# A change to a kernel

A Trainium2 kernel in raw Bass. Each change is traced through the code before it is run; then its result is given, and at the end why.

## The inputs

From the reference program:

~~~python
D_MODEL = 1024
BATCH = 1
SEQ = 256
DEPTH = 1
CHUNK = 64
CONV_WIDTH = 1024
CONV_K = 3
SSM_WIDTH = 512
SSM_GROUP = 16
SSM_GROUPS = SSM_WIDTH // SSM_GROUP
SSM_STATE = 64
DT_MIN = 1e-3
DT_MAX = 1e-1
N_BRANCHES = 2
IN_COLS = 3 * CONV_WIDTH + SSM_WIDTH + N_BRANCHES * D_MODEL
N_EXPERT_GROUPS = 4
EXPERTS_PER_GROUP = 8
N_EXPERTS = N_EXPERT_GROUPS * EXPERTS_PER_GROUP
EXPERT_FF = 512
TOP_K_INNER = 2
EPS = 1e-6
kernel_name = "hybrid_conv_s5_hiermoe_block"
_drawn_inputs = setup_inputs
def setup_inputs(seed: int = 0) -> dict:
    key = jax.random.key(seed)
    ks = jax.random.split(key, 24)
    f32 = jnp.float32
    nrm = lambda k, shape, scale: jax.random.normal(k, shape, f32) * scale
    L_, D = DEPTH, D_MODEL
    G, N, H = SSM_GROUPS, SSM_STATE, SSM_GROUP
    return {
        "x": nrm(ks[0], (BATCH, SEQ, D), 1.0),
        "norm_mix": 1.0 + nrm(ks[1], (L_, D), 0.01),
        "w_in": nrm(ks[2], (L_, D, IN_COLS), D ** -0.5),
        "conv_w": nrm(ks[3], (L_, CONV_K, 1, CONV_WIDTH), CONV_K ** -0.5),
        "conv_b": nrm(ks[4], (L_, CONV_WIDTH), 0.01),
        "w_conv_out": nrm(ks[5], (L_, CONV_WIDTH, D), CONV_WIDTH ** -0.5),
        "ssm_a_re": -0.5 + nrm(ks[6], (L_, G, N), 0.01),
        "ssm_a_im": jnp.pi * jnp.arange(N, dtype=f32)[None, None, :] + nrm(ks[7], (L_, G, N), 0.01),
        "ssm_log_dt": jax.random.uniform(ks[8], (L_, G), f32, math.log(DT_MIN), math.log(DT_MAX)),
        "ssm_b_re": nrm(ks[9], (L_, G, N, H), (2 * H) ** -0.5),
        "ssm_b_im": nrm(ks[10], (L_, G, N, H), (2 * H) ** -0.5),
        "ssm_c_re": nrm(ks[11], (L_, G, H, N), (2 * N) ** -0.5),
        "ssm_c_im": nrm(ks[12], (L_, G, H, N), (2 * N) ** -0.5),
        "ssm_d": nrm(ks[13], (L_, SSM_WIDTH), 1.0),
        "w_glu_a": nrm(ks[14], (L_, SSM_WIDTH, D), SSM_WIDTH ** -0.5),
        "w_glu_b": nrm(ks[15], (L_, SSM_WIDTH, D), SSM_WIDTH ** -0.5),
        "gate_bias": nrm(ks[16], (L_, N_BRANCHES, D), 0.01),
        "w_o": nrm(ks[17], (L_, D, D), D ** -0.5),
        "norm_ffn": 1.0 + nrm(ks[18], (L_, D), 0.01),
        "w_route_group": nrm(ks[19], (L_, D, N_EXPERT_GROUPS), D ** -0.5),
        "b_route_group": nrm(ks[20], (L_, N_EXPERT_GROUPS), 0.01),
        "w_route_expert": nrm(ks[21], (L_, D, N_EXPERTS), D ** -0.5),
        "b_route_expert": nrm(ks[22], (L_, N_EXPERTS), 0.01),
        "w_gate": nrm(jax.random.fold_in(ks[23], 0), (L_, N_EXPERTS, D, EXPERT_FF), D ** -0.5),
        "w_up": nrm(jax.random.fold_in(ks[23], 1), (L_, N_EXPERTS, D, EXPERT_FF), D ** -0.5),
        "w_down": nrm(jax.random.fold_in(ks[23], 2), (L_, N_EXPERTS, EXPERT_FF, D), EXPERT_FF ** -0.5),
        "norm_final": 1.0 + nrm(jax.random.fold_in(ks[23], 3), (D,), 0.01),
    }
def setup_inputs(seed=0):
    import zlib
    import numpy as np
    out = dict(_drawn_inputs(seed))
    spreads = {}
    factors = {'conv_b': 3.541,
     'ssm_a_re': 64.0,
     'ssm_log_dt': 16.452,
     'ssm_b_re': 25.32,
     'ssm_b_im': 17.075,
     'ssm_c_im': 12.059,
     'gate_bias': 8.0,
     'norm_ffn': 2.712,
     'b_route_group': 3.612,
     'b_route_expert': 8.0,
     'norm_final': 34.49,
     'ssm_a_im': 4.196,
     'ssm_c_re': 8.0}
    for name, (base, spread) in spreads.items():
        noise = np.random.default_rng([zlib.crc32(name.encode()), seed]).standard_normal(out[name].shape)
        drawn = base * np.exp(spread * noise) if base else spread * noise
        out[name] = __import__('jax').numpy.asarray(drawn.astype(out[name].dtype))
    for name, factor in factors.items():
        out[name] = (out[name] * factor).astype(out[name].dtype)
    return out
~~~

## The kernel

This version passes the check below. Parts that the changes do not touch are left out, as marked.

~~~python
from contextlib import ExitStack
import concourse.bass as bass
from concourse import mybir
D = 1024
T = 256
P = 128
KD = D // P
TB = T // P
SSM = 512
YB = SSM // P
GROUPS, STATE, GH = 32, 64, 16
ST = GROUPS * STATE // P
NEG, EG, NE = 4, 8, 32
FF = 512
KF = FF // P
EPS = 1e-6
UNIT = 4096
RING = 8
MIX_UNITS = 17
SLOTS = 32
PACK = P // SLOTS
PACKS = NE // PACK
PACK_UNITS = 12
ROUND_UNITS = PACKS * PACK_UNITS
BODY_PACKS = 2
BODY_UNITS = BODY_PACKS * PACK_UNITS
BODIES = PACKS // BODY_PACKS
ROUNDS = T // SLOTS
UNSELECTED = 1.0e4
TWO_PI = 6.283185307179586
PI_HI, PI_MID = 6.28125, 0.0019350051879882812
PI_LO = TWO_PI - PI_HI - PI_MID
ROUNDER = 12582912.0
PI_CLAMP = 3.1415925
EULER = 2.718281828459045
MASKED = -1.0e30
R_GMIX, R_CONVW, R_CONVB, R_GATEB, R_SSMD, R_ARE, R_AIM, N_ROWS = 0, 8, 32, 40, 56, 60, 76, 92
EVEN_BANKS, ODD_BANKS = (0, 1, 4, 5), (2, 3, 6, 7)
N_MAIN = 48
S5_LAG = 2
def mixer_schedule():
    order, step = [], 0
    for g in range(N_MAIN):
        order.append(("main", g))
        if g >= 4 and g % 2 == 0 and step < ST + S5_LAG:
            order.append(("s5", step))
            step += 1
    while step < ST + S5_LAG:
        order.append(("s5", step))
        step += 1
    return order
def block_kernel(nc, x_in, norm_mix, w_in, conv_w, conv_b, w_conv_out, a_re, a_im, log_dt, b_re, b_im,
# ... lines 53 to 57 left out
    ALU = mybir.AluOpType
    ACT = mybir.ActivationFunctionType
    AX = mybir.AxisListType
    SCHEDULE = mixer_schedule()
    ctx = ExitStack()
    with ctx:
        def sb(name, shape, dt=f32):
            return ctx.enter_context(nc.sbuf_tensor(name, shape, dt))
        def sem(name):
            return ctx.enter_context(nc.semaphore(name))
        ring = sb("ring", [P, RING, UNIT])
        hT = sb("hT", [P, KD, T])
        rows = sb("rows", [N_ROWS, P])
        cols = sb("cols", [P, 128])
        logdt_row = sb("logdt_row", [1, GROUPS])
        ident = sb("ident", [P, P])
        ones = sb("ones", [P, P])
        s5c = sb("s5c", [P, 16, ST])
        dt_t = sb("dt_t", [P, ST])
        eul = sb("eul", [P, ST])
        par_i = sb("par_i", [P, 1], i32)
        par = sb("par", [P, 2])
        sprod = sb("sprod", [P, 2, 2, T])
        lowT = sb("lowT", [P, 2, ST, 16])
        highT = sb("highT", [P, 2, ST, 16])
        ptmp = sb("ptmp", [P, 2, ST, 8])
        xs = sb("xs", [P, 2, T])
        v_sb = sb("v_sb", [P, 2, T + 2])
        ct = sb("ct", [P, 2, T])
        gate = sb("gate", [P, 2, T])
        stat = sb("stat", [P, 12])
        halfneg = sb("halfneg", [P, 2])
        wr = sb("wr", [P, KD, NEG + NE])
        br = sb("br", [P, NEG + NE])
        rs = sb("rs", [P, 16, TB])
        iota = sb("iota", [P, NE])
        slot_no = sb("slot_no", [P, SLOTS])
        member = sb("member", [P, TB, NE], bf16)
        upper16 = sb("upper16", [P, P], bf16)
        ones16 = sb("ones16", [P, P], bf16)
        cnt_f = sb("cnt_f", [P, 1])
        most = sb("most", [P, 1], i32)
        def region(name, n):
            flat = sb(name, [P, n])
            def view(at, *shape):
                size = 1
                for d in shape:
                    size *= d
                assert at + size <= n
                names = "abcd"[:len(shape)]
                form = f"p ({' '.join(names)}) -> p {' '.join(names)}"
                return flat[:, at:at + size].rearrange(form, **dict(zip(names, shape)))
            return view
        x_region = region("x_region", TB * D)
        x_sb = x_region(0, TB, D)
        rtmp = x_region(0, 4, T)
        turned = x_region(4 * T, 2, 2, T)
        h2_region = region("h2_region", TB * D)
        zb = h2_region(0, 2, ST, 2 * GH)
        zc = h2_region(D, 2, YB, 2, STATE)
        s_sb = h2_region(0, 4, 2, T)
        h2 = h2_region(0, TB, KD, P)
        m_region = region("m_region", KD * T)
        xn = m_region(0, TB, D)
        mixed = m_region(0, KD, T)
        y_sb = m_region(0, D)
        actT = m_region(D, KF, P)
        z_region = region("z_region", KD * T)
        bld = z_region(0, 2, ST, GH)
        btmp = z_region(512, 4, ST, GH)
        cld = z_region(1536, 2, YB, STATE)
        z_sb = z_region(0, KD, T)
        xT = z_region(0, KD, P)
        silu = z_region(1024, FF)
        act_sb = z_region(1536, KF, P)
        u_region = region("u_region", D)
        uT = u_region(0, YB, T)
        g_ffn = u_region(0, D)
        y_region = region("y_region", D)
        yT = y_region(0, YB, T)
        g_fin = y_region(0, D)
        bt_region = region("bt_region", YB * 2 * P)
        BT = bt_region(0, YB, 2, P)
        rt = bt_region(0, TB, 12, NE)
        ct_region = region("ct_region", 2 * YB * P)
        CT = ct_region(0, 2, YB, P)
        sel = ct_region(0, TB, PACK, SLOTS)
        wsel = ct_region(256, TB, PACK, SLOTS)
        weight = ct_region(576, TB, NE)
        rank = ct_region(640, TB, NE)
        wselT = ct_region(704, TB, P)
        rot_region = region("rot_region", UNIT)
        rot = rot_region(0, 2, 2, 4, T)
        extra = rot_region(0, UNIT)
        bank = [ctx.enter_context(nc.psum_tensor(f"bank{i}", [P, 512], f32)) for i in range(8)]
        loaded = [sem(f"loaded{i}") for i in range(RING)]
        extra_in = sem("extra_in")
        units_used = sem("units_used")
        x_in_s = [sem(f"x_in{i}") for i in range(TB)]
        rows_in = sem("rows_in")
        b_in = sem("b_in")
        c_in = sem("c_in")
        route_in = sem("route_in")
        ffn_in = sem("ffn_in")
        fin_in = sem("fin_in")
        consts = sem("consts")
        pool_step = sem("pool_step")
        act_step = sem("act_step")
        dve_step = sem("dve_step")
        sumsq = sem("sumsq")
        meansq = sem("meansq")
        rstd = sem("rstd")
        xn_ready = sem("xn_ready")
        cols_psum = sem("cols_psum")
        cols_ready = sem("cols_ready")
# ... lines 173 to 194 left out
        q_used = sem("q_used")
# ... lines 196 to 198 left out
        xs_ready = sem("xs_ready")
        z_ready = sem("z_ready")
        ya_psum = sem("ya_psum")
# ... lines 202 to 225 left out
        wselT_psum = sem("wselT_psum")
        wselT_ready = sem("wselT_ready")
        xT_act = sem("xT_act")
        xT_dve = sem("xT_dve")
        up_psum = sem("up_psum")
        silu_ready = sem("silu_ready")
        act_ready = sem("act_ready")
        actT_psum = sem("actT_psum")
        actT_ready = sem("actT_ready")
        down_psum = sem("down_psum")
        y_act = sem("y_act")
        y_dve = sem("y_dve")
        slots_moved = sem("slots_moved")
        moe_psum = sem("moe_psum")
        fg_ready = sem("fg_ready")
        out_act = sem("out_act")
        out_dve = sem("out_dve")
        stored = sem("stored")
        SKIPPED = MIX_UNITS % RING
        def mix_slot(u):
            return ring[:, u % RING, :]
        def mix_loaded(eng, u):
            eng.wait_ge(loaded[u % RING], 16 * (u // RING + 1))
        def w8(u):
            return mix_slot(u).rearrange("p (k n) -> p k n", k=KD)
        def w4(u):
            return mix_slot(u).rearrange("p (k n) -> p k n", k=4)
        U_U, U_XBC, U_CO, U_GA, U_GB, U_GLUB, U_GLUA, U_WO = 0, 1, 7, 9, 11, 13, 14, 15
        def psum_half(i):
            return bank[i // 2][:, (i % 2) * T:(i % 2) * T + T]
        def scaled_half(b, h):
            half = slice(512 * h, 512 * h + 512)
            return (h2[:, b, :, 64 * h:64 * h + 64].rearrange("p k q -> p q k"),
                    x_sb[:, b, half].rearrange("p (q k) -> p q k", k=KD),
                    g_ffn[:, half].rearrange("p (q k) -> p q k", k=KD))
        block = ctx.enter_context(nc.Block())
        @block.sync
        def _(sp):
            def in_cols(c0):
                return w_in[0].rearrange("(k p) n -> p k n", p=P)[:, :, c0:c0 + 512]
            xbc = [in_cols(part * D + half * 512) for half in range(2) for part in range(3)]
            co = w_conv_out[0].rearrange("(k p) n -> p k n", p=P)
# ... lines 268 to 273 left out
            for r, n, src in ((R_GMIX, KD, norm_mix[0]), (R_CONVW, 3 * KD, conv_w[0].rearrange("a b c -> (a b c)")),
                              (R_CONVB, KD, conv_b[0]), (R_GATEB, 2 * KD, gate_bias[0].rearrange("a c -> (a c)")),
                              (R_SSMD, YB, ssm_d[0]), (R_ARE, ST, a_re[0].rearrange("g n -> (g n)")),
                              (R_AIM, ST, a_im[0].rearrange("g n -> (g n)"))):
                sp.dma_start(rows[r:r + n, :], src.rearrange("(r c) -> r c", c=P)).then_inc(rows_in, 16)
            sp.dma_start(logdt_row[:], log_dt[0:1, :]).then_inc(rows_in, 16)
            for u, src in enumerate(sources):
                if u == 1:
                    for i, part in enumerate((b_re, b_im)):
                        sp.dma_start(bld[:, i], part[0].rearrange("(t g) n h -> (g n) t h", g=2)).then_inc(b_in, 16)
                    for i, part in enumerate((c_re, c_im)):
                        sp.dma_start(cld[:, i], part[0].rearrange("(b g) h n -> (g h) b n", g=8)).then_inc(c_in, 16)
                if u == 5:
                    sp.dma_start(wr[:, :, 0:NEG], w_rg[0].rearrange("(p k) n -> p k n", p=P)).then_inc(route_in, 16)
                    sp.dma_start(wr[:, :, NEG:], w_re[0].rearrange("(p k) n -> p k n", p=P)).then_inc(route_in, 16)
                    sp.dma_start(br[:, 0:NEG], b_rg.to_broadcast([P, NEG])).then_inc(route_in, 16)
                    sp.dma_start(br[:, NEG:], b_re_.to_broadcast([P, NE])).then_inc(route_in, 16)
                if u >= RING:
                    sp.wait_ge(units_used, u - RING + 1)
                sp.dma_start(mix_slot(u).rearrange("p (k n) -> p k n", k=src.shape[1]), src).then_inc(loaded[u % RING], 16)
            gate_v = w_gate[0].rearrange("e (p k) n -> p e (k n)", p=P)
            up_v = w_up[0].rearrange("e (p k) n -> p e (k n)", p=P)
            down_v = w_down[0].rearrange("e (p c) n -> p e (c n)", p=P)
            def load_round(used_base):
                with sp.Fori(0, BODIES) as it:
                    for v in range(BODY_UNITS):
                        pk, w = v // PACK_UNITS, v % PACK_UNITS
                        slot = (MIX_UNITS + v) % RING
                        dst, landed = (extra, extra_in) if v == 0 else (ring[:, slot, :], loaded[slot])
                        first = it * (BODY_PACKS * PACK) + pk * PACK
                        sp.wait_ge(units_used, used_base + it * BODY_UNITS + (v + MIX_UNITS - RING + 1))
                        if w < 8:
                            view = gate_v if w % 2 == 0 else up_v
                            src = view[:, bass.ds(first, PACK), (w // 2) * 1024:(w // 2 + 1) * 1024]
                        else:
                            src = down_v[:, bass.ds(first, PACK), (w - 8) * D:(w - 7) * D]
                        sp.dma_start(dst.rearrange("p (e n) -> p e n", e=PACK), src).then_inc(landed, 16)
            sp.wait_ge(s_ready, ST)
            load_round(0)
            sp.wait_ge(most_ready, 1)
            most_r = sp.value_load(most[0:1, 0:1], min_val=0, max_val=T)
            with sp.Fori(1, ROUNDS) as rnd:
                with sp.If(most_r > rnd * SLOTS):
                    load_round(rnd * ROUND_UNITS)
            for b, done in ((1, out_dve), (0, out_act)):
                sp.wait_ge(done, 1)
                sp.dma_start(out[0, b * P:(b + 1) * P, :], x_sb[:, b, :]).then_inc(stored, 16)
            sp.wait_ge(stored, 16 * TB)
        @block.gpsimd
        def _(pool):
            steps = [0]
            def link(ins):
                steps[0] += 1
                ins.then_inc(pool_step, 1)
                pool.wait_ge(pool_step, steps[0])
            nc.gpsimd.memset(halfneg[:], -0.5)
            nc.gpsimd.memset(eul[:], EULER)
            nc.gpsimd.memset(ones[:], 1.0)
            nc.gpsimd.memset(ones16[:], 1.0)
            nc.gpsimd.memset(zb, 0.0)
            nc.gpsimd.memset(v_sb[:], 0.0)
            nc.gpsimd.memset(lowT[:, 1], 0.0)
            nc.gpsimd.memset(highT[:, 1], 0.0)
            nc.gpsimd.memset(lowT[:, 0], 1.0)
            nc.gpsimd.memset(highT[:, 0], 1.0)
            link(nc.gpsimd.memset(ident[:], 0.0))
            nc.gpsimd.affine_select(out=ident[:], in_=ident[:], compare_op=ALU.not_equal, fill=1.0, base=0,
                                    pattern=[[-1, P]], channel_multiplier=1).then_inc(consts, 1)
            nc.gpsimd.affine_select(out=upper16[:], in_=ones[:], compare_op=ALU.is_gt, fill=0.0, base=0,
                                    pattern=[[1, P]], channel_multiplier=-1)
            nc.gpsimd.iota(iota[:], pattern=[[1, NE]], base=0, channel_multiplier=0,
                           allow_small_or_imprecise_dtypes=True)
            nc.gpsimd.iota(slot_no[:], pattern=[[1, SLOTS]], base=0, channel_multiplier=0,
                           allow_small_or_imprecise_dtypes=True).then_inc(slots_moved, 1)
            nc.gpsimd.iota(par_i[:], pattern=[[0, 1]], base=0, channel_multiplier=1).then_inc(consts, 1)
            pool.wait_ge(meansq, 1)
            nc.gpsimd.tensor_tensor(stat[:, 4:6], stat[:, 2:4], halfneg[:], ALU.pow).then_inc(rstd, 1)
            pool.wait_ge(cols_ready, 2)
            nc.gpsimd.tensor_tensor(dt_t[:], eul[:], s5c[:, 0, :], ALU.pow).then_inc(dt_ready, 1)
            pool.wait_ge(expo_ready, 1)
            nc.gpsimd.tensor_tensor(s5c[:, 2, :], eul[:], s5c[:, 1, :], ALU.pow).then_inc(rho_ready, 1)
            pool.wait_ge(powers_ready, 1)
            def rotations(b):
                if b >= 2:
                    pool.wait_ge(rot_used, b - 1)
                lo = [lowT[:, i, 4 * b:4 * b + 4, :].unsqueeze(2).to_broadcast([P, 4, 16, 16]) for i in range(2)]
                hi = [highT[:, i, 4 * b:4 * b + 4, :].unsqueeze(3).to_broadcast([P, 4, 16, 16]) for i in range(2)]
                o = [rot[:, b % 2, i].rearrange("p t (h l) -> p t h l", l=16) for i in range(2)]
                tmp = rtmp.rearrange("p t (h l) -> p t h l", l=16)
# ... lines 363 to 366 left out
                link(nc.gpsimd.tensor_tensor(tmp, lo[1], hi[0], ALU.mult))
                nc.gpsimd.tensor_tensor(o[1], o[1], tmp, ALU.add).then_inc(rot_ready, 1)
                pool.wait_ge(rot_ready, b + 1)
            def state_sums(t):
                s, sp = s_sb[:, t % 4], sprod[:, t % 2]
                pool.wait_ge(q_ready, t + 1)
                nc.gpsimd.tensor_tensor(s[:, 0, :], s[:, 0, :], sp[:, 1, :], ALU.subtract)
                nc.gpsimd.tensor_tensor(s[:, 1, :], s[:, 1, :], sp[:, 0, :], ALU.add).then_inc(s_ready, 1)
            rotations(0)
            rotations(1)
# ... lines 377 to 381 left out
            for b in range(TB):
                pool.wait_ge(x2_ready, 2 * b + 1)
                nc.gpsimd.tensor_tensor(*scaled_half(b, 0), ALU.mult).then_inc(xg_pool, 1)
            for n in range(2):
                pool.wait_ge(meansq, 2 + n)
                nc.gpsimd.tensor_tensor(stat[:, 4:6], stat[:, 2:4], halfneg[:], ALU.pow).then_inc(rstd, 1)
        @block.scalar
        def _(act):
            steps = [0]
            def link(ins):
                steps[0] += 1
                ins.then_inc(act_step, 1)
                act.wait_ge(act_step, steps[0])
# ... lines 395 to 422 left out
            def main(g):
                if g < 24:
                    j = g // 3
                    if g % 3 == 0:
                        act.wait_ge(xbc_psum, g + 1)
                        if j >= 2:
                            act.wait_ge(z_ready, j - 1)
                        nc.scalar.activation(xs[:, j % 2, :], bank[2 * (j % 2)][:, 0:T], ACT.Copy).then_inc(xs_ready, 1)
                elif g < 32:
                    n = g - 24
                    act.wait_ge(ya_psum, n + 1)
                    nc.scalar.activation(mixed[:, n, :], bank[n % 4][:, 0:T], ACT.Copy).then_inc(ya_ready, 1)
                elif g < 40:
# ... lines 436 to 446 left out
            def s5(t):
                if t >= 6 and (t - 6) % 4 == 0:
                    gelu((t - 6) // 4)
                if t == ST + S5_LAG - 1:
                    gelu(YB - 1)
            def gelu(b):
                act.wait_ge(ypre_ready, b + 1)
                nc.scalar.activation(yT[:, b, :], yT[:, b, :], ACT.Gelu_apprx_tanh).then_inc(y_ready, 1)
            for what, n in SCHEDULE:
                main(n) if what == "main" else s5(n)
            act.wait_ge(s_ready, ST)
            act.wait_ge(rot_ready, YB)
            for b in range(TB):
                act.dma_start(x_sb[:, b, :], x_in[0, b * P:(b + 1) * P, :]).then_inc(x_in_s[b], 16)
            act.dma_start(g_ffn, norm_ffn.to_broadcast([P, D])).then_inc(ffn_in, 16)
            act.wait_ge(ga_used, KD)
            for n in range(KD):
                act.wait_ge(glu_psum, 2 * n + 1)
                if n >= 2:
                    act.wait_ge(mixed_ready, n - 1)
                nc.scalar.activation(gate[:, n % 2, :], bank[2 * (n % 2)][:, 0:T], ACT.Sigmoid).then_inc(glu_sig, 1)
            act.wait_ge(glu_psum, 2 * KD)
            act.dma_start(g_fin, norm_final.unsqueeze(0).to_broadcast([P, D])).then_inc(fin_in, 16)
# ... lines 470 to 487 left out
            def experts(rnd):
                with act.Fori(0, BODIES) as it:
                    for pk in range(BODY_PACKS):
                        done = rnd * PACKS + it * BODY_PACKS + (pk + 1)
                        act.wait_ge(gather_psum, done * 2 - 1)
                        nc.scalar.activation(xT[:, 0:4, :], bank[6][:].rearrange("p (k s) -> p k s", k=4),
                                             ACT.Copy).then_inc(xT_act, 1)
                        act.wait_ge(wselT_psum, done)
                        nc.scalar.activation(wselT, bank[5][:, 0:TB * P].rearrange("p (b t) -> p b t", b=TB),
                                             ACT.Copy).then_inc(wselT_ready, 1)
                        act.wait_ge(up_psum, done)
                        nc.scalar.activation(silu, bank[4][:], ACT.Silu).then_inc(silu_ready, 1)
                        act.wait_ge(actT_psum, done)
                        nc.scalar.activation(actT, bank[4][:].rearrange("p (c s) -> p c s", c=KF),
                                             ACT.Copy).then_inc(actT_ready, 1)
                        act.wait_ge(down_psum, done)
                        nc.scalar.activation(y_sb[:, 0:512], bank[6][:], ACT.Copy).then_inc(y_act, 1)
            experts(0)
# ... lines 506 to 522 left out
        def _(dve):
            steps = [0]
            def link(ins):
                steps[0] += 1
                ins.then_inc(dve_step, 1)
                dve.wait_ge(dve_step, steps[0])
            V = nc.vector
            def mean_square():
                V.tensor_scalar(stat[:, 2:4], stat[:, 0:2], 1.0 / D, EPS, ALU.mult, ALU.add).then_inc(meansq, 1)
# ... lines 532 to 534 left out
            for b in range(TB):
                V.tensor_scalar(xn[:, b, :], x_sb[:, b, :], stat[:, 4 + b:5 + b], None, ALU.mult).then_inc(xn_ready, 1)
            dve.wait_ge(cols_ready, 2)
            dve.wait_ge(dt_ready, 1)
            are, aim = cols[:, R_ARE:R_ARE + ST], cols[:, R_AIM:R_AIM + ST]
            def c(i):
                return s5c[:, i, :]
# ... lines 542 to 592 left out
            def power(i, k, tbl):
                return tbl[:, i, :, k:k + 1]
# ... lines 595 to 629 left out
            def conv(j):
                s = j % 2
                w = [cols[:, R_CONVW + KD * i + j:R_CONVW + KD * i + j + 1] for i in range(3)]
                dve.wait_ge(xs_ready, j + 1)
                dve.wait_ge(xbc_psum, 3 * j + 3)
                link(V.tensor_tensor(v_sb[:, s, 2:T + 2], bank[2 * s + 1][:, T:2 * T], xs[:, s, :], ALU.mult))
                link(V.tensor_scalar(ct[:, 0, :], v_sb[:, s, 2:T + 2], w[2], cols[:, R_CONVB + j:R_CONVB + j + 1],
                                     ALU.mult, ALU.add))
                link(V.scalar_tensor_tensor(ct[:, 1, :], v_sb[:, s, 1:T + 1], w[1], ct[:, 0, :], ALU.mult, ALU.add))
                link(V.scalar_tensor_tensor(ct[:, 0, :], v_sb[:, s, 0:T], w[0], ct[:, 1, :], ALU.mult, ALU.add))
                V.tensor_tensor(z_sb[:, j, :], bank[2 * s + 1][:, 0:T], ct[:, 0, :], ALU.mult).then_inc(z_ready, 1)
                dve.wait_ge(z_ready, j + 1)
            def s5_step(t):
                b, q = t // 4, t % 4
# ... lines 644 to 660 left out
                if t >= 4:
                    dve.wait_ge(q_used, t - t % 2 - 2)
                V.tensor_tensor(s_sb[:, t % 4], zst, cos2, ALU.mult)
                ins = V.tensor_tensor(sprod[:, t % 2], zst, sin2, ALU.mult)
# ... lines 665 to 669 left out
            def y_pre(b):
                dve.wait_ge(q_used, 4 * b + 4)
                V.scalar_tensor_tensor(yT[:, b, :], uT[:, b, :], cols[:, R_SSMD + b:R_SSMD + b + 1],
                                       bank[6 + b % 2][:, 0:T], ALU.mult, ALU.add).then_inc(ypre_ready, 1)
            def main(g):
                if g < 24 and g % 3 == 2:
                    conv(g // 3)
                elif 32 <= g < 40:
                    n = g - 32
                    dve.wait_ge(ga_ready, n + 1)
                    V.tensor_tensor(mixed[:, n, :], mixed[:, n, :], gate[:, n % 2, :], ALU.mult).then_inc(ga_used, 1)
            def s5(t):
                if t < ST:
                    s5_step(t)
                if t >= 6 and (t - 6) % 4 == 0:
                    y_pre((t - 6) // 4)
                if t == ST + S5_LAG - 1:
                    y_pre(YB - 1)
# ... lines 688 to 691 left out
            for n in range(KD):
# ... lines 693 to 695 left out
                link(V.tensor_tensor(xs[:, 1, :], xs[:, 0, :], z_sb[:, n, :], ALU.mult))
                V.tensor_tensor(mixed[:, n, :], mixed[:, n, :], xs[:, 1, :], ALU.add).then_inc(mixed_ready, 1)
                dve.wait_ge(mixed_ready, n + 1)
            dve.wait_ge(ffn_in, 16)
# ... lines 700 to 712 left out
            def per_token(ap, n):
                return ap.unsqueeze(2).to_broadcast([P, TB, n])
            def over_tokens(ap, n):
                return ap.unsqueeze(1).to_broadcast([P, TB, n])
            def rcol(i, n=NE):
                return rt[:, :, i, 0:n]
            def first_match(hot, values, best, n, tmp):
                link(V.tensor_tensor(tmp, values, per_token(best, n), ALU.is_equal))
                link(V.scalar_tensor_tensor(tmp, tmp, -64.0, over_tokens(iota[:, 0:n], n), ALU.mult, ALU.add))
                link(V.tensor_reduce(rs[:, 15, :], tmp, AX.X, ALU.min))
                link(V.tensor_tensor(hot, tmp, per_token(rs[:, 15, :], n), ALU.is_equal))
# ... lines 724 to 762 left out
            def experts(rnd):
                with dve.Fori(0, BODIES) as it:
                    for pk in range(BODY_PACKS):
# ... lines 766 to 769 left out
                        V.tensor_tensor(sel, slot_no[:].unsqueeze(1).unsqueeze(1).to_broadcast(shape),
                                        rank[:, :, bass.ds(first, PACK)].unsqueeze(3).to_broadcast(shape),
                                        ALU.is_equal).then_inc(sel_ready, 1)
                        dve.wait_ge(sel_ready, done)
                        V.tensor_tensor(wsel, sel,
                                        weight[:, :, bass.ds(first, PACK)].unsqueeze(3).to_broadcast(shape),
                                        ALU.mult).then_inc(wsel_ready, 1)
                        dve.wait_ge(gather_psum, done * 2)
                        V.tensor_copy(xT[:, 4:8, :], bank[7][:].rearrange("p (k s) -> p k s", k=4)).then_inc(xT_dve, 1)
                        dve.wait_ge(silu_ready, done)
                        dve.wait_ge(up_psum, done)
                        V.tensor_tensor(act_sb.rearrange("p c q -> p q c"),
                                        silu.rearrange("p (q c) -> p q c", c=KF),
                                        bank[5][:].rearrange("p (q c) -> p q c", c=KF), ALU.mult).then_inc(act_ready, 1)
                        dve.wait_ge(down_psum, done)
                        V.tensor_copy(y_sb[:, 512:D], bank[7][:]).then_inc(y_dve, 1)
                V.tensor_scalar(slot_no[:], slot_no[:], float(SLOTS), None, ALU.add).then_inc(slots_moved, 1)
            experts(0)
            dve.wait_ge(most_ready, 1)
# ... lines 789 to 800 left out
            link(V.tensor_tensor(stat[:, 0:2], stat[:, 6:10:2], stat[:, 7:11:2], ALU.add))
            mean_square()
            dve.wait_ge(rstd, 3)
            V.tensor_scalar(x_sb[:, 1, :], x_sb[:, 1, :], stat[:, 5:6], None, ALU.mult).then_inc(out_dve, 1)
        @block.tensor
        def _(pe):
            MM = nc.tensor.matmul
            pe.wait_ge(consts, 1)
            pe.wait_ge(rows_in, 16 * 8)
            nc.tensor.transpose(bank[0][:, 0:N_ROWS], rows[:], ident[0:N_ROWS, 0:N_ROWS])
            MM(bank[0][:, 128:128 + GROUPS], ones[0:1, :], logdt_row[:], start=True, stop=True).then_inc(cols_psum, 1)
            for b in range(TB):
                pe.wait_ge(xn_ready, b + 1)
                for k in range(KD):
                    ins = nc.tensor.transpose(psum_half(8 + k)[:, b * P:(b + 1) * P], xn[:, b, k * P:(k + 1) * P], ident[:])
                    if b == TB - 1:
                        ins.then_inc(hT_psum, 1)
            owed = [0]
            def project(dst, w, n, rhs, done, kn=KD):
                for k in range(kn):
                    ins = MM(dst, w[:, k, n * P:(n + 1) * P], rhs[:, k, :], start=k == 0, stop=k == kn - 1)
                    if k == 0 and owed[0]:
                        ins.then_inc(units_used, owed[0])
                        owed[0] = 0
                return ins.then_inc(done, 1)
            mix_loaded(pe, U_U)
            for i, k in enumerate(EVEN_BANKS + ODD_BANKS):
                pe.wait_ge(*((hT_act, i + 1) if i < 4 else (hT_dve, i - 3)))
                ins = MM(psum_half(4), w8(U_U)[:, k, 0:P], hT[:, k, :], start=i == 0, stop=i == KD - 1)
            ins.then_inc(u_psum, 1)
            for n in range(1, YB):
                project(psum_half(4 + n), w8(U_U), n, hT, u_psum)
            owed[0] += 1
            pe.wait_ge(zb_ready, 1)
            for i in range(2):
                for b in range(YB):
                    ins = nc.tensor.transpose(bank[4 + i][:, b * P:(b + 1) * P],
                                              zb[:, i, 4 * b:4 * b + 4, :].rearrange("p t h -> p (t h)"), ident[:])
            ins.then_inc(bt_psum, 1)
            pe.wait_ge(zc_ready, 1)
            for i in range(2):
                for b in range(YB):
                    ins = nc.tensor.transpose(bank[6 + i][:, b * P:(b + 1) * P],
                                              zc[:, i, b].rearrange("p g n -> p (g n)"), ident[:])
            ins.then_inc(bt_psum, 1)
            def main(g):
                if g < 24:
                    j, part = g // 3, g % 3
                    unit = U_XBC + 3 * (j // 4) + part
                    if g == 0:
                        pe.wait_ge(cols_ready, 2)
                    if g == 3:
                        pe.wait_ge(u_ready, YB)
                    if part == 0 and j >= 2:
                        pe.wait_ge(z_ready, j - 1)
                    mix_loaded(pe, unit)
                    s = 2 * (j % 2)
                    dst = (bank[s][:, 0:T], bank[s + 1][:, 0:T], bank[s + 1][:, T:2 * T])[part]
                    project(dst, w8(unit), j % 4, hT, xbc_psum)
                elif g < 32:
                    n = g - 24
                    if n == 0:
                        pe.wait_ge(z_ready, KD)
                    if n >= 4:
                        pe.wait_ge(ya_ready, n - 3)
                    mix_loaded(pe, U_CO + n // 4)
                    project(bank[n % 4][:, 0:T], w8(U_CO + n // 4), n % 4, z_sb, ya_psum)
                elif g < 40:
                    n = g - 32
                    pe.wait_ge(*((ya_ready, n + 5) if n < 4 else (ga_ready, n - 3)))
                    mix_loaded(pe, U_GA + n // 4)
                    project(bank[n % 4][:, 0:T], w8(U_GA + n // 4), n % 4, hT, ga_psum)
                else:
                    n = g - 40
                    pe.wait_ge(*((ga_ready, n + 5) if n < 4 else (gb_ready, n - 3)))
                    mix_loaded(pe, U_GB + n // 4)
                    project(bank[n % 4][:, 0:T], w8(U_GB + n // 4), n % 4, hT, gb_psum)
                if g in (11, 23):
                    owed[0] += 3
                if g >= 24 and g % 4 == 3:
                    owed[0] += 1
            def s5(t):
                if t < ST and t % 2 == 0:
                    b, q = t // 4, t % 4
                    if t == 0:
                        pe.wait_ge(bt_ready, 1)
                        pe.wait_ge(u_ready, YB)
                    if t >= 2:
                        pe.wait_ge(bu_used, t)
                    for i in range(2):
                        for n in range(2):
                            r = slice(32 * (q + n), 32 * (q + n) + 32)
                            ins = MM(bank[4 + n][:, i * T:(i + 1) * T], BT[r, b, i, :], uT[r, b, :],
                                     start=True, stop=True)
                    ins.then_inc(bu_psum, 2)
                if t > S5_LAG and t % 2:
# ... lines 897 to 903 left out
                    for i in range(2):
                        for n in range(2):
                            c = slice(32 * (q + n), 32 * (q + n) + 32)
                            ins = MM(bank[6 + b % 2][c, 0:T], CT[:, i, b, c], s_sb[:, (t + n) % 4, i, :],
                                     start=i == 0, stop=i == 1)
                    ins.then_inc(q_used, 2)
            for what, n in SCHEDULE:
                main(n) if what == "main" else s5(n)
            def project_out(k):
                pe.wait_ge(mixed_ready, k + 1)
                mix_loaded(pe, U_WO + k // 4)
                for b in range(TB):
                    for h in range(2):
                        ins = MM(bank[4 + 2 * b + h][:], mixed[:, k, b * P:(b + 1) * P],
                                 w4(U_WO + k // 4)[:, k % 4, 512 * h:512 * h + 512], start=k == 0, stop=k == KD - 1)
                        if k == KD - 1:
                            ins.then_inc(wo_psum, 1)
            pe.wait_ge(y_ready, YB)
            pe.wait_ge(gb_ready, KD)
            for n in range(KD):
# ... lines 924 to 950 left out
            for b in range(TB):
                n = NEG + NE
                for k in range(KD):
                    ins = MM(bank[4][:, b * n:(b + 1) * n], hT[:, k, b * P:(b + 1) * P], wr[:, k, :],
                             start=k == 0, stop=k == KD - 1)
            ins.then_inc(logits_psum, 1)
            pe.wait_ge(member_ready, 1)
            MM(bank[5][:, 0:NE], upper16[:], member[:, 0, :], start=True, stop=True)
            MM(bank[5][:, NE:2 * NE], ones16[:], member[:, 0, :], start=True, stop=False)
            MM(bank[5][:, NE:2 * NE], upper16[:], member[:, 1, :], start=False, stop=True)
            MM(bank[5][:, 2 * NE:3 * NE], ones16[:], member[:, 0, :], start=True, stop=False)
            MM(bank[5][:, 2 * NE:3 * NE], ones16[:], member[:, 1, :], start=False, stop=True).then_inc(rank_psum, 1)
            def experts(rnd):
                with pe.Fori(0, BODIES) as it:
                    for pk in range(BODY_PACKS):
                        expert_pack(rnd, it, pk)
            def expert_pack(rnd, it, pk):
                done = rnd * PACKS + it * BODY_PACKS + (pk + 1)
                def unit(w):
                    v = pk * PACK_UNITS + w
                    u = MIX_UNITS + v
                    bodies = rnd * BODIES + it
                    if v == 0:
                        pe.wait_ge(extra_in, (bodies + 1) * 16)
                        return extra.rearrange("p (e n) -> p e n", e=PACK)
                    slot = u % RING
                    per_body = BODY_UNITS // RING - (slot == SKIPPED)
                    fills = bodies * per_body + (u // RING + 1 - (slot == SKIPPED))
                    pe.wait_ge(loaded[slot], fills * 16)
                    return ring[:, slot, :].rearrange("p (e n) -> p e n", e=PACK)
                pe.wait_ge(sel_ready, done)
                if pk == 0:
                    pe.wait_ge(h2_ready, TB)
                for k in range(KD):
                    for b in range(TB):
                        ins = MM(bank[6 + k // 4][:, (k % 4) * P:(k % 4 + 1) * P], h2[:, b, k, :],
                                 sel[:, b].rearrange("p e s -> p (e s)"), start=b == 0, stop=b == TB - 1)
                    if k % 4 == 3:
                        ins.then_inc(gather_psum, 1)
                pe.wait_ge(wsel_ready, done)
                for b in range(TB):
                    ins = nc.tensor.transpose(bank[5][:, b * P:(b + 1) * P],
                                              wsel[:, b].rearrange("p e s -> p (e s)"), ident[:])
                ins.then_inc(wselT_psum, 1)
                pe.wait_ge(xT_act, done)
                for w in range(8):
                    if w == 1:
                        pe.wait_ge(wselT_ready, done)
                    if w == 4:
                        pe.wait_ge(xT_dve, done)
                    wt = unit(w)
                    for kk in range(2):
                        k = 2 * (w // 2) + kk
                        for e in range(PACK):
                            q = slice(SLOTS * e, SLOTS * e + SLOTS)
                            ins = MM(bank[4 + w % 2][q, :], xT[:, k, q], wt[:, e, 512 * kk:512 * kk + 512],
# ... lines 1007 to 1009 left out
                    else:
                        ins.then_inc(up_psum, 1)
                pe.wait_ge(up_psum, done)
                pe.sem_inc(units_used, 1)
                pe.wait_ge(act_ready, done)
                for c in range(KF):
                    ins = nc.tensor.transpose(bank[4][:, c * P:(c + 1) * P], act_sb[:, c, :], ident[:])
                ins.then_inc(actT_psum, 1)
                pe.wait_ge(actT_ready, done)
                for c in range(KF):
                    wt = unit(8 + c)
# ... lines 1021 to 1027 left out
                    else:
                        ins.then_inc(down_psum, 1)
                pe.wait_ge(down_psum, done)
                pe.sem_inc(units_used, 1)
                pe.wait_ge(y_act, done)
                pe.wait_ge(y_dve, done)
                for b in range(TB):
                    for h in range(2):
# ... lines 1036 to 1044 left out
_INS = ["x", "norm_mix", "w_in", "conv_w", "conv_b", "w_conv_out", "ssm_a_re", "ssm_a_im", "ssm_log_dt",
# ... lines 1046 to 1048 left out
def kernel(**inputs):
# ... lines 1050 to 1054 left out
    for name in _INS:
        a = np.ascontiguousarray(inputs[name])
        arrays[f"in_{name}"] = a
        args.append(nc.dram_tensor(f"in_{name}", a.shape, mybir.dt.from_np(a.dtype), kind="ExternalInput").ap())
    args.append(nc.dram_tensor("out_dram", (1, T, D), mybir.dt.float32, kind="ExternalOutput").ap())
# ... lines 1060 to 1063 left out
~~~

## The check

Each version is built for the chip and then run in the instruction-level simulator with its race detector on. The run must end, and the outputs must be finite and agree with the reference within bounds. A version can fail by a data race, a semaphore race, a deadlock, NaN or inf, wrong values, a read of memory that it has not written, or a refusal by the build. The simulator fills memory that was never written with NaN and refuses most reads of bytes that still belong to an earlier tile. The race detector takes semaphore waits and drains, with what follows from them, as order. Queue order serves between TensorE's matmuls and transposes, except in the row-tile case below; on another engine it does not order a compute instruction's write after an earlier compute instruction's read, whatever the distance. It also counts as data races, when nothing orders them, two engines on one PSUM bank and 32-partition quadrant, reads included; two matmuls from different row tiles of one tiling mode into one bank and quadrant; and two Pool instructions in which different Q7 cores both read or both write the same 16 partitions, the cores being counted from each operand's start partition. A wait on an engine's compute instruction covers its earlier compute instructions. Most reads of SBUF or PSUM bytes last written under another tensor's name are refused, padding included.

## Change 1, to the kernel above

~~~diff
--- before.py
+++ after.py
@@ -77,14 +77,7 @@
         eul = sb("eul", [P, ST])
         par_i = sb("par_i", [P, 1], i32)
         par = sb("par", [P, 2])
-        sprod = sb("sprod", [P, 2, 2, T])
-        lowT = sb("lowT", [P, 2, ST, 16])
-        highT = sb("highT", [P, 2, ST, 16])
         ptmp = sb("ptmp", [P, 2, ST, 8])
-        xs = sb("xs", [P, 2, T])
-        v_sb = sb("v_sb", [P, 2, T + 2])
-        ct = sb("ct", [P, 2, T])
-        gate = sb("gate", [P, 2, T])
         stat = sb("stat", [P, 12])
         halfneg = sb("halfneg", [P, 2])
         wr = sb("wr", [P, KD, NEG + NE])
@@ -136,22 +129,30 @@
         y_region = region("y_region", D)
         yT = y_region(0, YB, T)
         g_fin = y_region(0, D)
-        bt_region = region("bt_region", YB * 2 * P)
-        BT = bt_region(0, YB, 2, P)
-        rt = bt_region(0, TB, 12, NE)
-        ct_region = region("ct_region", 2 * YB * P)
-        CT = ct_region(0, 2, YB, P)
-        sel = ct_region(0, TB, PACK, SLOTS)
-        wsel = ct_region(256, TB, PACK, SLOTS)
-        weight = ct_region(576, TB, NE)
-        rank = ct_region(640, TB, NE)
-        wselT = ct_region(704, TB, P)
+        conv_region = region("conv_region", 8 * T + 8)
+        xs = conv_region(0, 2, T)
+        v_sb = conv_region(2 * T, 2, T + 2)
+        ct = conv_region(4 * T + 4, 2, T)
+        gate = conv_region(6 * T + 4, 2, T)
+        rt = conv_region(0, TB, 12, NE)
+        sel = conv_region(768, TB, PACK, SLOTS)
+        wsel = conv_region(1024, TB, PACK, SLOTS)
+        wselT = conv_region(1280, TB, P)
+        weight = conv_region(1536, TB, NE)
+        rank = conv_region(1600, TB, NE)
+        s5_region = region("s5_region", UNIT)
+        BT = s5_region(0, YB, 2, P)
+        CT = s5_region(1024, 2, YB, P)
+        sprod = s5_region(2048, 2, 2, T)
+        lowT = s5_region(3072, 2, ST, 16)
+        highT = s5_region(3584, 2, ST, 16)
+        extra1 = s5_region(0, UNIT)
         rot_region = region("rot_region", UNIT)
         rot = rot_region(0, 2, 2, 4, T)
-        extra = rot_region(0, UNIT)
+        extra0 = rot_region(0, UNIT)
         bank = [ctx.enter_context(nc.psum_tensor(f"bank{i}", [P, 512], f32)) for i in range(8)]
         loaded = [sem(f"loaded{i}") for i in range(RING)]
-        extra_in = sem("extra_in")
+        extra_in = [sem(f"extra_in{i}") for i in range(2)]
         units_used = sem("units_used")
         x_in_s = [sem(f"x_in{i}") for i in range(TB)]
         rows_in = sem("rows_in")
@@ -241,7 +242,8 @@
         out_act = sem("out_act")
         out_dve = sem("out_dve")
         stored = sem("stored")
-        SKIPPED = MIX_UNITS % RING
+        extra = (extra0, extra1)
+        SKIPPED = [(MIX_UNITS + v) % RING for v in range(len(extra))]
         def mix_slot(u):
             return ring[:, u % RING, :]
         def mix_loaded(eng, u):
@@ -299,7 +301,7 @@
                     for v in range(BODY_UNITS):
                         pk, w = v // PACK_UNITS, v % PACK_UNITS
                         slot = (MIX_UNITS + v) % RING
-                        dst, landed = (extra, extra_in) if v == 0 else (ring[:, slot, :], loaded[slot])
+                        dst, landed = (extra[v], extra_in[v]) if v < len(extra) else (ring[:, slot, :], loaded[slot])
                         first = it * (BODY_PACKS * PACK) + pk * PACK
                         sp.wait_ge(units_used, used_base + it * BODY_UNITS + (v + MIX_UNITS - RING + 1))
                         if w < 8:
@@ -309,6 +311,7 @@
                             src = down_v[:, bass.ds(first, PACK), (w - 8) * D:(w - 7) * D]
                         sp.dma_start(dst.rearrange("p (e n) -> p e n", e=PACK), src).then_inc(landed, 16)
             sp.wait_ge(s_ready, ST)
+            sp.wait_ge(q_used, ST)
             load_round(0)
             sp.wait_ge(most_ready, 1)
             most_r = sp.value_load(most[0:1, 0:1], min_val=0, max_val=T)
@@ -331,7 +334,7 @@
             nc.gpsimd.memset(ones[:], 1.0)
             nc.gpsimd.memset(ones16[:], 1.0)
             nc.gpsimd.memset(zb, 0.0)
-            nc.gpsimd.memset(v_sb[:], 0.0)
+            nc.gpsimd.memset(v_sb, 0.0)
             nc.gpsimd.memset(lowT[:, 1], 0.0)
             nc.gpsimd.memset(highT[:, 1], 0.0)
             nc.gpsimd.memset(lowT[:, 0], 1.0)
@@ -816,8 +819,10 @@
                     if b == TB - 1:
                         ins.then_inc(hT_psum, 1)
             owed = [0]
-            def project(dst, w, n, rhs, done, kn=KD):
+            def project(dst, w, n, rhs, done, kn=KD, arrives=None):
                 for k in range(kn):
+                    if arrives is not None:
+                        pe.wait_ge(arrives, k + 1)
                     ins = MM(dst, w[:, k, n * P:(n + 1) * P], rhs[:, k, :], start=k == 0, stop=k == kn - 1)
                     if k == 0 and owed[0]:
                         ins.then_inc(units_used, owed[0])
@@ -859,12 +864,12 @@
                     project(dst, w8(unit), j % 4, hT, xbc_psum)
                 elif g < 32:
                     n = g - 24
-                    if n == 0:
+                    if n == 1:
                         pe.wait_ge(z_ready, KD)
                     if n >= 4:
                         pe.wait_ge(ya_ready, n - 3)
                     mix_loaded(pe, U_CO + n // 4)
-                    project(bank[n % 4][:, 0:T], w8(U_CO + n // 4), n % 4, z_sb, ya_psum)
+                    project(bank[n % 4][:, 0:T], w8(U_CO + n // 4), n % 4, z_sb, ya_psum, arrives=z_ready if n == 0 else None)
                 elif g < 40:
                     n = g - 32
                     pe.wait_ge(*((ya_ready, n + 5) if n < 4 else (ga_ready, n - 3)))
@@ -970,12 +975,12 @@
                     v = pk * PACK_UNITS + w
                     u = MIX_UNITS + v
                     bodies = rnd * BODIES + it
-                    if v == 0:
-                        pe.wait_ge(extra_in, (bodies + 1) * 16)
-                        return extra.rearrange("p (e n) -> p e n", e=PACK)
+                    if v < len(extra):
+                        pe.wait_ge(extra_in[v], (bodies + 1) * 16)
+                        return extra[v].rearrange("p (e n) -> p e n", e=PACK)
                     slot = u % RING
-                    per_body = BODY_UNITS // RING - (slot == SKIPPED)
-                    fills = bodies * per_body + (u // RING + 1 - (slot == SKIPPED))
+                    per_body = BODY_UNITS // RING - (slot in SKIPPED)
+                    fills = bodies * per_body + (u // RING + 1 - (slot in SKIPPED))
                     pe.wait_ge(loaded[slot], fills * 16)
                     return ring[:, slot, :].rearrange("p (e n) -> p e n", e=PACK)
                 pe.wait_ge(sel_ready, done)
~~~

### Trace

1. The hunks, in order.
 - Declarations: the separate tensors sprod, lowT, highT, xs, v_sb, ct and gate go.
 - Regions: bt_region and ct_region go. conv_region (8T+8 = 2056 floats) holds xs, v_sb, ct, gate and the routing views rt, sel, wsel, wselT, weight, rank. s5_region (4096 floats) holds BT, CT, sprod, lowT, highT and `extra1`.
 - Semaphores: extra_in becomes a list of two.
 - SKIPPED becomes a list over two slots.
 - load_round: v = 0 and v = 1 go to the extra buffers.
 - SP gains `sp.wait_ge(q_used, ST)`.
 - The Pool memset takes the view `v_sb`.
 - project gains `arrives`.
 - PE main, g in 24..31: the z_ready KD wait moves from n == 0 to n == 1, and n == 0 waits per k.
 - unit(): two extras, and fills use `slot in SKIPPED`.

2. Space. Removed per partition: 1024+512+512+512+516+512+512+1024+1024 = 6148 floats, or 24592 B; with v_sb's 2064 B rounded up to 2080 it is 24608 B. Added: 8224 + 16384 = 24608 B. The growth is 16 B unpadded, or nil at 32 B rounding. The printed tensors sum to 227948 B before and 227964 B after, against 229376 B active; rounding of the small tensors is unchanged. There is no new demand beyond that.

3. Offsets in conv_region. xs is 0..512, v_sb 512..1028, ct 1028..1540, gate 1540..2052, within 2056. rt takes 768, sel 768..1024, wsel 1024..1280, wselT 1280..1536, weight 1536..1600, rank 1600..1664. The later views do not overlap each other. All lie under one tensor name, so no read falls on bytes owned by another name.

4. Can routing writes race with the last users of xs and gate? The last xs read is in `V.tensor_tensor(mixed[:, n, :], mixed[:, n, :], xs[:, 1, :], ALU.add).then_inc(mixed_ready, 1)`, followed by `dve.wait_ge(mixed_ready, n + 1)`, so at n = 7 the DVE's earlier reads are complete. conv's reads of v_sb are linked, and its last ct read ends in `dve.wait_ge(z_ready, j + 1)`. ACT writes wselT only after wselT_psum, which follows wsel_ready from DVE, later still. The hidden lines 693-695, which probably hold the gate read, and 470-487, 700-712 and 724-762 are not guessed at. Closed on the printed lines.

5. s5_region: who still uses it when extra1 lands? BT is 0..1024, CT 1024..2048, sprod 2048..3072, lowT 3072..3584, highT 3584..4096. SP waits s_ready 16, then q_used 16. PE adds 2 at odd t = 3, 5, ..., 17: eight times, 16 in all. The last such matmul reads CT and follows every BT matmul (t ≤ 14). Pool's last `s_ready` follows its sprod reads. lowT and highT are read in rotations, and rotations(3) must precede state_sums(12), since that waits for a DVE product needing rot block 3. The order holds.

6. Could the new SP wait hang? Before it SP has only the mix loads; u = 16 needs units_used 9. PE counts 1 (U), 3 and 3 (XBC), then U_CO at g = 27 and 31, giving 9 at the first matmul of g = 32. s5(17) falls at g = 38 and uses units already issued. No cycle.

7. Ring counts. SKIPPED = [1, 2]. Slot 2: mix units 2 and 10 give 32; v = 9 has u = 26, fills 4 - 1 = 3, wait 48; v = 17 has u = 34, fills 5 - 1 = 4, wait 64; per_body is 3 - 1 = 2, so body 1 waits 80 and 96. Slot 1: units 1 and 9, then v = 8 (u = 25) waits 48. Slot 3 stays at 3 per body: v = 2 (u = 19) waits 48. The counts agree. Each extra semaphore has one load per body; reloading extra1 in body `it` needs units_used 24·it + 11, which covers v = 1 of the body before. No two loads in flight share one.

8. The z_ready move: which dependences did the wait at n == 0 carry? One is z_sb[:, k, :]. Now `pe.wait_ge(arrives, k + 1)` precedes each matmul k, and z_ready k+1 means z_sb block k is written. That data dependence closes.

9. The other is PSUM reuse. g = 24 writes `bank[n % 4][:, 0:T]`, so bank 0. Who last used it? conv j = 6 has s = 0: g = 18 writes bank[0][:, 0:T], and ACT reads it in `nc.scalar.activation(xs[:, j % 2, :], bank[2 * (j % 2)][:, 0:T], ACT.Copy).then_inc(xs_ready, 1)` after xbc_psum 19. DVE conv(6) waits xs_ready 7 and then raises z_ready to 7. So z_ready ≥ 7 is what shows PE that ACT is done with bank 0. The old wait of 8 gave it.

10. With the change, the first matmul of g = 24 waits for z_ready 1 only. PE's latest earlier z_ready wait is g = 21 (j = 7, part 0): z_ready 6, which is conv(5). z_ready 7 comes only before k = 6, after six matmuls have overwritten bank 0. For comparison, g = 25 writes bank 1 behind z_ready 8, so it is safe.

11. Does another wait order the read? `mix_loaded(pe, U_CO)` is unit 7, loaded with no ring wait. s5 steps before g = 24 are t = 7 at g = 18, t = 8 at g = 20, t = 9 at g = 22. s5(8) waits bu_used 8, met by DVE s5_steps through t = 7. s5(9) contracts states 6 and 7, so it needs Pool's sums for t = 7, fed by DVE s5_step(7). In the schedule DVE runs s5_step(7) after main(18) and conv(6) only at g = 20. So none of these reaches xs_ready 7. Lines 897-903 hide s5's own waits, but the operands shown ask nothing of conv(6). ACT's s5 only runs gelu, and PE waits y_ready in print only after the schedule.

12. The consequence: a TensorE write and a ScalarE read of bank 0, all quadrants, same columns, with nothing ordering them. The Trainium skill's PSUM page says two engines on one bank and quadrant must be semaphore-guarded, as the hardware does not arbitrate. PE's own queue does not order ACT's read.

13. Weighing: the moved buffers, counts and SP wait hold. The lost WAR guard on bank 0 at g = 24 is missing on every schedule, even if ACT usually finishes in time, because between these two engines the detector counts only semaphore waits and drains, with what follows from them. Overwritten xs values would be a second effect. The forecast is a data race between PE's first U_CO matmul and ACT's copy for j = 6.

Verdict before the run: it fails with a data race (chance of passing: 7 in 100).

### Result

The version failed with a data race.

~~~text
PsumBankConflict: PSUM bank conflict (core 0): PE WRITE(bank0) and the earlier Activation READ(bank0) both use PSUM bank 0, partitions 0-31, and nothing orders them: the earlier instruction is Activation instruction #27 and engine PE is only synchronized with Activation instructions through #25.
Prior Instruction I-593 : ACT Activation wait:S[z_ready]>=5 out=[dt.float32@conv_region_set:[[2056, 128], [1, 256]]] in=[dt.float32@bank0_set:[[512, 128], [1, 256]], 0, 1, 0] func=ActivationFunctionType.Copy  update:S[xs_ready]++1
Current Instruction I-2082 :  PE Matmult out=[dt.float32@bank0_set:[[512, 128], [1, 256]]] in=[dt.float32@z_region_set:[[2048, 128], [1, 256]], dt.float32@ring_set+28672:[[32768, 128], [1, 128]]] start_tensor_calc=True stop_tensor_calc=False tile_size=(128, 128) tile_position=(0, 0)  update:S[units_used]+=3
~~~

## Trying a fix

Steps 9 to 12 found this. I-593 is ACT's copy for j = 6, I-2082 the matmul of `g == 24`, `k == 0`; PE knows Activation only through #25, not #27. The repair must supply `xs_ready` 7, raised by that copy, before bank 0 is overwritten.

~~~diff
--- before.py
+++ after.py
@@ -865,4 +865,6 @@
                 elif g < 32:
                     n = g - 24
+                    if n == 0:
+                        pe.wait_ge(xs_ready, KD - 1)
                     if n == 1:
                         pe.wait_ge(z_ready, KD)
~~~

`xs_ready` 7 orders ACT's last read of bank 0 before the first U_CO matmul, while the per-k `z_ready` waits remain. ACT's copy needs only `xbc_psum` 19 and `z_ready` 5, so no cycle forms. The eighth increment follows the seventh on ACT, a pattern that DVE's waits already rely on. Buffers and counts are unchanged; the main risk is a second fault in the moved regions, whose users are partly left out. A pass is likely. Chance of passing: 88 in 100.

The patched version passed the check.

The pass confirms that `pe.wait_ge(xs_ready, KD - 1)` restores the missing order in this checker; the patched version was not run on a chip. It cures the fault without excess order, and keeps the moved regions and the per-k waits. It gives up only the start of g = 24 before ACT's copy has ended. No hunk was tested alone.

## Why change 1 failed

The deciding rule is in the Trainium skill's PSUM page: two engines on one bank and quadrant need semaphore order. Before the change, the wait for `z_ready` 8 at n == 0 gave it, because conv(6) waits for ACT's copy before it raises `z_ready` to 7. That page says the hardware does not arbitrate: two such accesses that overlap raise an error, and the reader mostly gets wrong data. This version was not run on a chip.

The trace in hindsight. The forecast was right. Steps 9 and 10 decided it. Step 6's "only the mix loads" is too narrow, since SP also issues the small loads (`rows`, `logdt_row`, `bld`, `cld`, `wr`, `br`) and waits for `s_ready` there, but the printed small loads have no wait of their own and the `s_ready` wait was there before, so its conclusion stands. Step 11's claim that nothing else ordered the copy leaned partly on left-out s5 lines; the message settles it. Step 4 and the rotation order in step 5 also touch left-out lines; the patched version's pass settles them for this checker.

To carry over. When a whole-buffer wait is split into per-block waits, list what else the old count proved, such as another engine having finished reading the PSUM bank about to be written. That proof must hold before the first matmul into that bank, from a wait there or from an earlier one; a wait before a later k comes too late.
